# A change to a kernel

A Trainium2 kernel in raw Bass. Each change is traced through the code before it is run; then its result is given, and at the end why.

## The inputs

From the reference program:

~~~python
D_MODEL = 1024
BATCH = 1
SEQ = 512
DEPTH = 2
D_MIX = D_MODEL
SSD_HEADS = 8
SSD_HEAD_DIM = 64
SSD_WIDTH = SSD_HEADS * SSD_HEAD_DIM
SSD_GROUPS = 2
SSD_STATE = 128
SSD_CONV = 4
SSD_CHUNK = 128
SSD_CONV_DIM = SSD_WIDTH + 2 * SSD_GROUPS * SSD_STATE
MLA_HEADS = 4
MLA_Q_LORA = 256
MLA_KV_LORA = 128
MLA_NOPE = 64
MLA_ROPE = 32
MLA_V = 64
MLA_QK = MLA_NOPE + MLA_ROPE
MLA_WIDTH = MLA_HEADS * MLA_V
ROPE_BASE = 10000.0
MOBA_HEADS = 4
MOBA_HEAD_DIM = 64
MOBA_WIDTH = MOBA_HEADS * MOBA_HEAD_DIM
MOBA_BLOCK = 256
MOBA_TOPK = 3
Q_BLOCK = 128
REL_BUCKETS = 32
REL_MAX_DIST = 128
N_EXPERTS = 16
N_EXPERT_GROUPS = 4
EXPERTS_PER_GROUP = N_EXPERTS // N_EXPERT_GROUPS
TOPK_GROUPS = 1
TOPK_EXPERTS = 2
D_EXPERT = 512
EPS = 1e-6
IN_SIZES = (SSD_WIDTH, SSD_CONV_DIM, SSD_HEADS, MLA_Q_LORA, MLA_KV_LORA, MLA_ROPE, MOBA_WIDTH, MOBA_WIDTH, MOBA_WIDTH)
N_IN = sum(IN_SIZES)
kernel_name = "hybrid_ssd_mla_moba_moe_block"
~~~

The reference program's inputs, by name, type and shape:

~~~text
x: float32 [1, 512, 1024]
c: float32 [1, 1024]
ada_w: float32 [2, 1024, 6144]
ada_b: float32 [2, 6144]
norm_mix_g: float32 [2, 1024]
norm_ffn_g: float32 [2, 1024]
w_in: float32 [2, 1024, 2728]
ssd_conv_w: float32 [2, 4, 1024]
ssd_conv_b: float32 [2, 1024]
ssd_dt_bias: float32 [2, 8]
ssd_a_log: float32 [2, 8]
ssd_d: float32 [2, 8]
ssd_norm_g: float32 [2, 512]
mla_q_norm_g: float32 [2, 256]
mla_w_uq: float32 [2, 256, 384]
mla_kv_norm_g: float32 [2, 128]
mla_w_ukv: float32 [2, 128, 512]
mla_q_gain: float32 [2, 96]
mla_k_gain: float32 [2, 96]
mla_out_g: float32 [2, 256]
moba_q_gain: float32 [2, 64]
moba_k_gain: float32 [2, 64]
moba_out_g: float32 [2, 256]
rel_bias: float32 [32, 4]
w_out: float32 [2, 1024, 1024]
router_w: float32 [1024, 16]
router_bias: float32 [16]
moe_w_gate: float32 [2, 16, 1024, 512]
moe_w_up: float32 [2, 16, 1024, 512]
moe_w_down: float32 [2, 16, 512, 1024]
~~~

## The kernel

This version passes the check below. Parts that the changes do not touch are left out, as marked.

~~~python
from contextlib import ExitStack
import numpy as np
import concourse.bass as bass
from concourse import mybir
F32 = mybir.dt.float32
F32R = mybir.dt.float32r
I32 = mybir.dt.int32
ACT = mybir.ActivationFunctionType
ALU = mybir.AluOpType
AX = mybir.AxisListType
P = 128
S, D, DEPTH = 512, 1024, 2
T = S // P
# ... lines 14 to 20 left out
NT = 24
# ... lines 22 to 75 left out
        self.eng, self.sem, self.n = eng, sem, 0
# ... lines 77 to 80 left out
def trunk(nc, A, out, cpack, bucket_oh, relv, hf_rows, y_rows, mod_rows):
    ctx = ExitStack()
    address = {}
    def sb(name, shape, dt=F32):
        address[name] = -(-nc.sbuf_base // 32) * 32
        return ctx.enter_context(nc.sbuf_tensor(name, shape, dt))
    sems = []
    def sem(name):
        sems.append(ctx.enter_context(nc.semaphore(name)))
        return sems[-1]
# ... lines 91 to 104 left out
    pos_i = sb("pos_i", [P, 2, T], I32)
# ... lines 106 to 170 left out
    chosen = view(0, 2 * T, D)
# ... lines 172 to 189 left out
    IN_ORDER = (3, 1, 2, 0, 4, 5)
    yL = view(6816, KD, S, of=work_r)
    out_hi = [biasm_r[:, :, :].rearrange("p a b -> p (a b)")] + [view(n, 2048, of=work_r) for n in (17600, 12288, 14336)]
    def hi_chunk(j, k):
        _, a0, _, buf = next(h for h in hi_parts if h[0] == j and h[1] <= k < h[2])
# ... lines 195 to 261 left out
    zero_wr = sem("further_rows_zeroed")
# ... lines 263 to 299 left out
    bm_cp = sem("b_rows_and_cb_copied")
    xde_dn = sem("xdt_done")
    seg_dn = sem("decay_difference_done")
    seg_ex = sem("decay_exponential_done")
    m_dn = sem("ssd_scores_done")
    yd_ps = sem("y_diag_in_psum")
    yo_ps = sem("y_off_in_psum")
    yo_used = sem("y_off_scaled")
    st_ps = sem("state_in_psum")
    h_dn = sem("state_updated")
    xd_dn = sem("skip_product_done")
    y_dn = sem("ssd_chunk_done")
    ysq = sem("ssd_squares_summed")
    xrs = sem("x_rstd_done")
    crs = sem("latent_rstd_done")
    yrs = sem("mixer_rstd_done")
    hss = sem("head_squares_summed")
    hrs = sem("head_rstd_done")
    qkv_ps = sem("mla_qkv_in_psum")
    qkv_ev = sem("mla_qkv_copied")
    kr_dn = sem("rope_done")
    stg = sem("head_staged")
    qk_ps = sem("qk_transposed")
    q_sb = sem("q_columns_out")
    k_sb = sem("k_columns_out")
    s_ps = sem("scores_in_psum")
    s_sb = sem("scores_biased_and_max")
    p_dn = sem("probs_done")
    pt_ps = sem("probs_transposed")
    pt_ev = sem("probs_columns_out")
    pv_ps = sem("pv_in_psum")
    o_dn = sem("head_output_done")
    yss = sem("mixer_squares_summed")
    yn = sem("mixer_normed")
    yn_ssd = sem("ssd_and_moba_normed")
    yc_ps = sem("mixer_transposed")
    yc_hi = sem("mixer_columns_high_out")
    yc_ev = sem("mixer_columns_out")
    out_w_hi = sem("w_out_high_done")
    out_w_lo = sem("w_out_low_done")
    hf_wr = sem("ffn_rows_stored")
    rt_ps = sem("router_in_psum")
    rt_ex = sem("router_exp_done")
    rt_rows = sem("router_rows_in_psum")
    both_dn = sem("choice_done")
    cmp_dn = sem("comparisons_done")
    rk_ps = sem("ranks_in_psum")
    pos_dn = sem("positions_done")
    sel_dn = sem("slot_selectors_done")
    tab_ps = sem("slot_table_in_psum")
    tab_sb = sem("slot_table_out")
    gat = [sem(f"tokens_gathered{n}") for n in range(2)]
    xt_ps = sem("expert_tokens_transposed")
    xt_ev = sem("expert_tokens_columns_out")
    xl_dn = sem("expert_tokens_low_done")
    w_hi = sem("weights_high_done")
    w_lo = sem("weights_low_done")
    d_hi = sem("down_weights_high_done")
    d_lo = sem("down_weights_low_done")
    hl_lo = sem("hidden_columns_low_done")
    gu_ps = sem("gate_up_in_psum")
    sil = sem("gate_silu_done")
    hid_dn = sem("hidden_done")
    ht_ps = sem("hidden_transposed")
    ht_ev = sem("hidden_columns_out")
    y_ps = sem("expert_out_in_psum")
    y_ev = sem("expert_out_scaled")
    yw = [sem(f"expert_out_stored{n}") for n in range(2)]
    turn = sem("further_tile_turn")
    ov_w = sem("further_weights_loaded")
    ov_g = sem("further_tokens_gathered")
    ov_xp = sem("further_tokens_transposed")
    ov_xe = sem("further_tokens_out")
    ov_gu = sem("further_gate_up_in_psum")
    ov_si = sem("further_silu_done")
    ov_hd = sem("further_hidden_done")
    ov_hp = sem("further_hidden_transposed")
    ov_he = sem("further_hidden_out")
    ov_yp = sem("further_out_in_psum")
    ov_ye = sem("further_out_scaled")
# ... lines 380 to 390 stand in the diff
        src = A["ada_w"][0:1, :, 512 * b:512 * b + 512].rearrange("l (k p) n -> p (l k) n", p=P)
        sp.dma_start(start_bufs[b].rearrange("p (k n) -> p k n", k=KD), src).then_inc(first_ada_ld[b], 16)
    def load_first_in(sp, layer):
        b, w = IN_ORDER[0], min(512, NIN - 512 * IN_ORDER[0])
        src = A["w_in"][bass.ds(layer, 1), :, 512 * b:512 * b + w].rearrange("l (k p) n -> p (l k) n", p=P)
        sp.dma_start(slots[1][:, 0:KD * w].rearrange("p (k n) -> p k n", k=KD), src
                     ).then_inc(next_in0, 16)
    def load_mix_gain(sp, layer):
        sp.dma_start(gain[:], A["norm_mix_g"][bass.ds(layer, 1)].broadcast_to([P, D])).then_inc(next_g, 16)
    first_raw, first_lo = slots[1], slots_r[1]
    first_hi = view(8192, 4096, of=work_r)
    def first_in_hi(a):
        a.wait_ge(next_in0, 16)
        for half in range(2):
            cols = slice(2048 * half, 2048 * half + 2048)
            a.activation(first_hi[:, cols], first_raw[:, cols], ACT.Copy).then_inc(in_w_hi, 1)
    def first_in_lo(v, half, highs):
        cols = slice(2048 * half, 2048 * half + 2048)
        v.wait_ge(in_w_hi, highs + half + 1)
        v.tensor_tensor(first_lo[:, cols], first_raw[:, cols], first_hi[:, cols].bitcast(F32), ALU.subtract
                        ).then_inc(in_w_lo, 1)
    def mix_gain(v):
        v.wait_ge(next_g, 16)
        v.scalar_tensor_tensor(mod[:, D:2 * D], mod[:, D:2 * D], 1.0, gain[:], ALU.add, ALU.mult)
    start_acc = [view(16384 + 512 * j, 512) for j in range(2)]
    one_hot = work[0:33, 12288:12932]
    bias_rows = view(13312, MH, 640)
    with nc.Block() as block:
        @block.sync
        def _(sp):
            sp.dma_start(cst[:], cpack).then_inc(par, 16)
            sp.dma_start(one_hot, bucket_oh).then_inc(slot_ld[2], 16)
            sp.dma_start(prow[0:KD, :], A["c"].rearrange("a (k p) -> (a k) p", p=P)).then_inc(modb_ld, 16)
            first_ada(sp, 0)
            first_ada(sp, 1)
            sp.dma_start(sml[0:32, 0:4], A["rel_bias"]).then_inc(gain_ld, 16)
            sp.dma_start(mod[:, 0:2 * D], A["ada_b"][0:1, 0:2 * D].broadcast_to([P, 2 * D])).then_inc(next_b, 16)
            first_ada(sp, 2)
            first_ada(sp, 3)
            load_mix_gain(sp, 0)
            load_first_in(sp, 0)
            sp.dma_start(x[:], A["x"].rearrange("a (t p) d -> p (a t) d", p=P)).then_inc(slot_ld[0], 16)
            sp.dma_start(rw[:], A["router_w"].rearrange("(p k) e -> p k e", p=P)).then_inc(slot_ld[0], 16)
            sp.dma_start(rbias[:], A["router_bias"].rearrange("(a e) -> a e", a=1).broadcast_to([P, NE])
                         ).then_inc(slot_ld[0], 16)
            sp.wait_ge(ach, 6)
            sp.dma_start(relv, bias_rows).then_inc(slot_ld[1], 16)
            sp.wait_ge(slot_ld[1], 16)
            sp.wait_ge(slot_ld[0], 48)
        @block.tensor
        def _(pe):
            def first_ada_block(b, bank):
                pe.wait_ge(first_ada_ld[b], 16)
                w = start_bufs[b].rearrange("p (k n) -> p k n", k=KD)
                for k in range(KD):
                    mm = pe.matmul(ps[bank][:, :], csil[:, k:k + 1].to_broadcast([P, P]), w[:, k, :],
                                   start=k == 0, stop=k == KD - 1)
                mm.then_inc(ada_ps, 1)
            def first_ada_total(j, bank):
                pe.wait_ge(ada_sm, KD * (j + 1))
                pe.matmul(ps[bank][:, :], ones, start_acc[j], start=True, stop=True).then_inc(ada_ps, 1)
            pe.wait_ge(par, 16)
            pe.wait_ge(modb_ld, 16)
            pe.transpose(ps[5][:, 0:KD], prow[0:KD, :], cst[0:KD, C_ID:C_ID + KD]).then_inc(acc_ps, 1)
            pe.wait_ge(ach, 1)
            first_ada_block(0, 6)
            pe.wait_ge(gain_ld, 16)
            pe.wait_ge(vch, 1)
            for h in range(MH):
                w = sml[0:33, h:h + 1].to_broadcast([33, P])
                pe.matmul(ps[h][:, :], w, one_hot[:, 0:512], start=True, stop=True)
                pe.matmul(ps[4][:, P * h:P * h + P], w, one_hot[:, 512:640], start=True, stop=True).then_inc(acc_ps, 1)
            first_ada_total(0, 7)
            first_ada_block(2, 5)
            pe.wait_ge(ach, 3)
            first_ada_total(1, 0)
        @block.vector
        def _(v):
            def first_ada_sum(j, b):
                acc, w = start_acc[j], start_bufs[b].rearrange("p (k n) -> p k n", k=KD)
                v.wait_ge(first_ada_ld[b], 16)
                for k in range(KD):
                    if k:
                        v.wait_ge(ada_sm, KD * j + k)
                        ins = v.scalar_tensor_tensor(acc, w[:, k, :], csil[:, k:k + 1], acc, ALU.mult, ALU.add)
                    else:
                        ins = v.tensor_scalar(acc, w[:, 0, :], csil[:, 0:1], None, ALU.mult)
                    ins.then_inc(ada_sm, 1)
            def first_ada_out(n, b, bank):
                v.wait_ge(ada_ps, n + 1)
                m_ = mod[:, 512 * b:512 * b + 512]
                v.tensor_tensor(m_, ps[bank][:, :], m_, ALU.add).then_inc(g_used, 1)
            v.wait_ge(slot_ld[2], 16)
            v.wait_ge(gain_ld, 16)
            v.tensor_copy(sml[32:33, 0:4], work[32:33, 12928:12932]).then_inc(vch, 1)
            v.wait_ge(par, 16)
            v.tensor_copy(ident16, ident)
            v.tensor_copy(negt16, negt)
            v.wait_ge(ach, 1)
            first_ada_sum(0, 1)
            v.wait_ge(next_b, 16)
            first_ada_out(0, 0, 6)
            first_ada_out(1, 1, 7)
            first_ada_sum(1, 3)
            first_ada_out(2, 2, 5)
            first_ada_out(3, 3, 0)
            v.wait_ge(g_used, 4)
            mix_gain(v)
            first_in_lo(v, 0, 0)
            first_in_lo(v, 1, 0)
        @block.scalar
        def _(a):
            a.wait_ge(acc_ps, 1)
            a.activation(csil[:], ps[5][:, 0:KD], ACT.Silu).then_inc(ach, 1)
            for h in range(MH):
                a.wait_ge(acc_ps, h + 2)
                a.activation(bias_rows[:, h, 0:512], ps[h][:, :], ACT.Copy).then_inc(ach, 1)
            a.activation(bias_rows[:, :, 512:640], ps[4][:, :].rearrange("p (h n) -> p h n", h=MH), ACT.Copy
                         ).then_inc(ach, 1)
            first_in_hi(a)
    nc.all_engine_barrier(sems_to_clear=all_sems)
# ... lines 512 to 570 left out
    with nc.Fori(0, DEPTH) as L:
        def at_layer(ap, names="a n"):
            return ap[bass.ds(L, 1)]
        with nc.Block() as block:
            def load_in(engine, i):
                b, w = IN_ORDER[i], in_width[IN_ORDER[i]]
                src = A["w_in"][bass.ds(L, 1), :, 512 * b:512 * b + w].rearrange("l (k p) n -> p (l k) n", p=P)
                engine.dma_start(slots[RING["in", b]][:, 0:KD * w].rearrange("p (k n) -> p k n", k=KD), src
                                 ).then_inc(slot_ld[RING["in", b]], 16)
            @block.sync
            def _(sp):
                def load_out(b):
                    sp.wait_ge(*read_by_pe("in", IN_ORDER[4 + b]))
                    src = A["w_out"][bass.ds(L, 1), :, 512 * b:512 * b + 512].rearrange("l (k p) n -> p (l k) n", p=P)
                    sp.dma_start(slots[RING["out", b]].rearrange("p (k n) -> p k n", k=KD), src
                                 ).then_inc(slot_ld[RING["out", b]], 16)
                def load_mla():
                    slot, loaded = slots[RING["mla", 0]], slot_ld[RING["mla", 0]]
                    src = A["mla_w_uq"][bass.ds(L, 1)].rearrange("l (k p) n -> p (l k) n", p=P)
                    sp.dma_start(slot[:, 0:768].rearrange("p (k n) -> p k n", k=2), src).then_inc(loaded, 16)
                    src = A["mla_w_ukv"][bass.ds(L, 1)].rearrange("l p n -> p (l n)")
                    sp.dma_start(slot[:, 768:1280], src).then_inc(loaded, 16)
                def load_ada(m, half):
                    layer, b = ada_block(m, L)
                    buf, loaded, _ = ada_piece(m, half)
                    src = A["ada_w"][bass.ds(layer, 1), 512 * half:512 * half + 512, 512 * b:512 * b + 512]
                    sp.dma_start(buf.rearrange("p (k n) -> p k n", k=4), src.rearrange("l (k p) n -> p (l k) n", p=P)
                                 ).then_inc(loaded, 16)
                def load_ada_bias(j, loaded):
                    layer, b = ada_block(4 * j, L)
                    src = A["ada_b"][bass.ds(layer, 1), 512 * b:512 * b + 2048].rearrange("l (r n) -> (l r) n", r=4)
                    sp.dma_start(ada_rows(j)[0:P:32, :], src).then_inc(loaded, 16)
                def load_bias(n):
                    src = bass.AP(tensor=relv.tensor, offset=relv.offset + 640 * 2 * n + P - 1,
# ... lines 605 to 607 left out
                rows = [(A["ssd_conv_w"][bass.ds(L, 1)].rearrange("l k (f p) -> (l k f) p", p=P), 0, 32, P),
                        (A["ssd_conv_b"][bass.ds(L, 1)].rearrange("l (f p) -> (l f) p", p=P), 32, 8, P),
                        (A["mla_q_norm_g"][bass.ds(L, 1)].rearrange("l (f p) -> (l f) p", p=P), 40, 2, P),
                        (A["mla_kv_norm_g"][bass.ds(L, 1)].rearrange("l (f p) -> (l f) p", p=P), 42, 1, P),
                        (A["ssd_norm_g"][bass.ds(L, 1)].rearrange("l (f p) -> (l f) p", p=P), 43, 4, P),
                        (A["mla_out_g"][bass.ds(L, 1)].rearrange("l (f p) -> (l f) p", p=P), 47, 2, P),
                        (A["moba_out_g"][bass.ds(L, 1)].rearrange("l (f p) -> (l f) p", p=P), 49, 2, P),
                        (A["mla_q_gain"][bass.ds(L, 1)], 51, 1, DQ), (A["mla_k_gain"][bass.ds(L, 1)], 52, 1, DQ),
                        (A["moba_q_gain"][bass.ds(L, 1)], 53, 1, HP), (A["moba_k_gain"][bass.ds(L, 1)], 54, 1, HP)]
                for src, r0, nr, w in rows:
                    sp.dma_start(prow[r0:r0 + nr, 0:w], src).then_inc(par, 16)
                for n, name in enumerate(("ssd_dt_bias", "ssd_a_log", "ssd_d")):
                    sp.dma_start(hpar[:, n, :], A[name][bass.ds(L, 1)].broadcast_to([P, NH])).then_inc(par, 16)
# ... lines 621 to 655 left out
                sp.dma_start(mod[:, 2 * D:4 * D], mod_rows[bass.ds(L, 1), 2 * D:4 * D].broadcast_to([P, 2 * D])
                             ).then_inc(modb_ld, 16)
                sp.wait_ge(pv_ps, 8 * T)
                sp.dma_start(mod[:, 4 * D:], mod_rows[bass.ds(L, 1), 4 * D:].broadcast_to([P, 2 * D])).then_inc(modb_ld, 16)
# ... lines 660 to 662 left out
                def load_expert(n, j, number):
                    w, k = ((w_gate, KD), (w_up, KD), (w_down, 4))[j]
                    sp.dma_start(slots[n].rearrange("p (k n) -> p k n", k=k),
                                 w[bass.ds(L * NE + number, 1)].rearrange("o p k n -> p (o k) n")
# ... lines 667 to 670 left out
                sp.dma_start(gain[:], A["norm_ffn_g"][bass.ds(L, 1)].broadcast_to([P, D])).then_inc(gain_ld, 16)
# ... lines 672 to 698 left out
                load_first_in(sp, (L + 1) % DEPTH)
                sp.dma_start(mod[:, 0:2 * D], mod_rows[bass.ds(L + 1, 1), 0:2 * D].broadcast_to([P, 2 * D])
                             ).then_inc(next_b, 16)
                sp.wait_ge(y_ps, 2 * (NTL - 1))
                load_mix_gain(sp, (L + 1) % DEPTH)
                sp.wait_ge(next_b, 16)
                nov = sp.value_load(ctl[0:1, 0:1], min_val=0, max_val=NOV)
                with sp.If(nov > 1):
                    with sp.Fori(0, NOV - 1) as i:
                        with sp.If(nov > i + 1):
                            sp.wait_ge(turn, i + 1)
                            eid = sp.value_load(ctl[0:1, bass.ds(i + 2, 1)], min_val=0, max_val=NE - 1)
                            for j, (w, k) in enumerate(((w_gate, KD), (w_up, KD), (w_down, 4))):
                                sp.dma_start(FURTHER[j].rearrange("p (k n) -> p k n", k=k),
                                             w[bass.ds(L * NE + eid, 1)].rearrange("o p k n -> p (o k) n")
                                             ).then_inc(ov_w, 16)
            @block.tensor
            def _(pe):
# ... lines 717 to 752 left out
                def keep_warm(count):
                    for _ in range(count):
# ... lines 755 to 758 left out
                for i, b in enumerate(IN_ORDER):
                    wd = in_width[b]
                    w_parts = [in_part(b, half) for half in range(2)]
                    for t in range(T):
# ... lines 763 to 766 left out
                        for k in range(KD):
# ... lines 768 to 771 left out
                            _, lo, hi = (ap.rearrange("p (k n) -> p k n", k=4)[:, k % 4, :] for ap in w_parts[k // 4])
# ... lines 773 to 1019 left out
                def out_products(b, t, ks, opens=False, closes=False):
                    n = group_no[("out", b, t)]
                    for k in ks:
                        if t == 0 and k % 4 in (0, 2):
                            pe.wait_ge(out_w_lo, 2 * b + k // 4 + 1)
                        _, lo, hi = (ap.rearrange("p (k n) -> p k n", k=4)[:, k % 4, :] for ap in out_part(b, k // 4))
# ... lines 1026 to 1084 left out
                def gate_up(e, odd, first=False):
                    pe.wait_ge(xl_dn, 2 * e + 2)
                    if not first:
# ... lines 1088 to 1102 left out
                def down(e, odd, first=False):
# ... lines 1104 to 1106 left out
                    if not first:
# ... lines 1108 to 1126 left out
                gate_up(0, 0, first=True)
                turn_x(1, 1)
                turn_h(0)
                for e in range(1, NTL):
# ... lines 1131 to 1133 left out
                    down(e - 1, (e - 1) % 2, first=e == 1)
# ... lines 1135 to 1141 left out
                with pe.If(nov > 1):
                    pe.wait_ge(y_ev, 2 * NTL)
                    with pe.Fori(0, NOV - 1) as i:
                        with pe.If(nov > i + 1):
# ... lines 1146 to 1178 left out
            @block.scalar
            def _(a):
# ... lines 1181 to 1187 left out
                def in_weights_hi(i):
                    if i:
                        a.wait_ge(*in_loaded(IN_ORDER[i]))
                    for half in range(2):
                        raw, _, hi = in_part(IN_ORDER[i], half)
# ... lines 1193 to 1328 left out
                def out_weights_hi(b, half):
                    if half == 0:
                        a.wait_ge(*out_loaded(b))
                    raw, _, hi = out_part(b, half)
# ... lines 1333 to 1410 left out
                def weights_hi(e, odd, parts, first=False):
                    for m in parts:
                        j, k0, k1, buf = hi_parts[m]
                        if m % 2 == 0:
                            a.wait_ge(*expert_loaded(e, odd, j))
                            if not first:
# ... lines 1417 to 1419 left out
                for t in range(T):
# ... lines 1421 to 1423 left out
                    if t == T - 2:
                        weights_hi(0, 0, (0,), first=True)
# ... lines 1426 to 1431 left out
                weights_hi(0, 0, (1, 2, 3), first=True)
# ... lines 1433 to 1437 left out
                def silu(e, first=False):
                    a.wait_ge(gu_ps, 2 * e + 1)
                    if not first:
# ... lines 1441 to 1455 left out
                def expert_turn(e, odd, first=False):
                    silu(e, first)
# ... lines 1458 to 1463 left out
                for e in range(NTL - 1):
                    expert_turn(e, e % 2, first=e == 0)
# ... lines 1466 to 1472 left out
                with a.If(nov > 1):
                    with a.Fori(0, NOV - 1) as i:
                        with a.If(nov > i + 1):
# ... lines 1476 to 1483 left out
            @block.vector
            def _(v):
# ... lines 1486 to 1541 left out
                def mixer_rows(combine):
                    g_ = mod[:, D:2 * D]
                    def chosen_added(t, j):
                        if combine:
                            if j == 0:
                                v.wait_ge(cg[t], 32)
                            else:
                                v.wait_ge(vch, step.n)
                            ins = v.scalar_tensor_tensor(x[:, t, :], chosen[:, 2 * t + j, :], w12[:, j, t:t + 1],
# ... lines 1551 to 1600 left out
                with v.If(L > 0):
                    mixer_rows(True)
                vch1 = step.n
                with v.If(L < 1):
# ... lines 1605 to 1947 left out
                v.tensor_copy(pos_i[:].rearrange("p a t -> p (a t)"), pf).then_inc(pos_dn, 1)
# ... lines 1949 to 1968 left out
                def hidden(e, first=False):
                    v.wait_ge(sil, e + 1)
                    v.wait_ge(gu_ps, 2 * e + 2)
                    if not first:
                        v.wait_ge(ht_ps, e)
                    v.tensor_tensor(hid, ps[1][:, :], sg, ALU.mult).then_inc(hid_dn, 1)
                def y_out(e, odd, first=False, halves=(0, 1)):
                    if not first:
# ... lines 1977 to 1980 left out
                                        gf[:, 512 * b:512 * b + 512], ALU.mult).then_inc(y_ev, 1)
                def x_low(e):
                    for j in range(2):
                        v.wait_ge(xt_ev, 2 * e + (1 + j))
                        v.tensor_tensor(xeL[:, 4 * j:4 * j + 4, :], ps[2 + j][:, :].rearrange("p (k n) -> p k n", k=4),
                                        xeT_r[:, 4 * j:4 * j + 4, :].bitcast(F32),
                                        ALU.subtract).then_inc(xl_dn, 1)
                def expert_turn(e, odd, first=False):
                    weights_lo(e + 1, 1 - odd, (0, 1))
                    hidden(e, first)
                    x_low(e + 1)
                    weights_lo(e + 1, 1 - odd, (2, 3))
                def hidden_low(e):
                    v.wait_ge(ht_ev, e + 1)
                    v.tensor_tensor(hT_lo, ps[4][:, :].rearrange("p (k n) -> p k n", k=4), hT_r.bitcast(F32),
                                    ALU.subtract).then_inc(hl_lo, 1)
                def down_lo(e, odd, parts=(0, 1, 2)):
                    for m in parts:
                        k0, k1, buf = down_high(e)[m]
                        v.wait_ge(d_hi, 3 * e + (m + 1))
                        cols = slice(1024 * k0, 1024 * k1)
                        v.tensor_tensor(slots_r[3 * odd + 2][:, cols], slots[3 * odd + 2][:, cols], buf.bitcast(F32),
                                        ALU.subtract).then_inc(d_lo, 1)
                weights_lo(0, 0, (1,))
                x_low(0)
                weights_lo(0, 0, (2, 3))
                for e in range(NTL - 1):
                    expert_turn(e, e % 2, first=e == 0)
                    if e:
                        y_out(e - 1, (e - 1) % 2, first=e <= 2)
                    hidden_low(e)
                    down_lo(e, e % 2)
                v.wait_ge(pos_dn, 2)
                nov = v.value_load(ctl[0:1, 0:1], min_val=0, max_val=NOV)
                def slot_tokens(n):
                    v.tensor_tensor(over_hot, bc(cst[:, C_IOTA:C_IOTA + P].unsqueeze(1), T, P),
                                    bc(over_tok[:, n, :].unsqueeze(2), T, P), ALU.is_equal)
                def add_by_token(n, b, t):
                    x_ = x[:, t, 512 * b:512 * b + 512]
                    return v.scalar_tensor_tensor(x_, ps[2 * t + b][:, :], over_w[:, t, n:n + 1], x_, ALU.mult, ALU.add)
                hidden(NTL - 1)
                v.wait_ge(hid_dn, NTL)
                slot_tokens(0)
                down_lo(NTL - 1, (NTL - 1) % 2, (0, 1))
                y_out(NTL - 2, (NTL - 2) % 2)
                down_lo(NTL - 1, (NTL - 1) % 2, (2,))
                hidden_low(NTL - 1)
                e = NTL - 1
                first_in_lo(v, 0, 2 * (len(IN_ORDER) - 1))
                y_out(e, e % 2, halves=(0,))
                first_in_lo(v, 1, 2 * (len(IN_ORDER) - 1))
                y_out(e, e % 2, halves=(1,))
                v.wait_ge(next_b, 16)
                mix_gain(v)
                with v.If(nov > 1):
                    for n in range(1, NOV):
                        with v.If(nov > n):
                            for b in range(2):
                                for t in range(T):
                                    v.wait_ge(cb_ps, 2 * T * (n - 1) + T * b + t + 1)
                                    ins = add_by_token(n - 1, b, t)
                            ins.then_inc(ov_x, 1)
                            v.wait_ge(ov_si, n)
                            v.tensor_tensor(hid, ps[1][:, :], sg, ALU.mult).then_inc(ov_hd, 1)
                            v.wait_ge(ov_hd, n)
                            slot_tokens(n)
                            v.wait_ge(ov_x, n)
                            v.tensor_copy(over_w[:, :, 0:1], over_w[:, :, n:n + 1])
                            v.wait_ge(ov_yp, n)
                            v.tensor_tensor(ysb[:, 0, 0:512], ps[6][:, :], gf[:, 0:512], ALU.mult)
                            v.tensor_tensor(ysb[:, 0, 512:1024], ps[7][:, :], gf[:, 512:1024], ALU.mult).then_inc(ov_ye, 1)
                            v.wait_ge(cb_ps, 2 * T * (n + 1))
                for b in range(2):
                    for t in range(T):
                        v.wait_ge(cb_ps, T * b + t + 1)
                        add_by_token(0, b, t)
            @block.gpsimd
            def _(g):
                step = Counted(g, gch)
                def rstd(dst, src, width, done):
# ... lines 2061 to 2072 stand in the diff
                step(g.memset(zeros, 0.0))
                y3_ = y_rows.rearrange("(p n) d -> p n d", n=NT)[:, NE:NT, :]
                g.dma_start(y3_.rearrange("p n (b m) -> p (n b) m", b=2),
                            zeros.unsqueeze(1).to_broadcast([P, 2 * (NT - NE), 512])).then_inc(zero_wr, 16)
                def store_ada_rows(j):
                    layer, b = (L, 4 + 4 * j) if j < 2 else (L + 1, 0)
                    g.wait_ge(ada_row, 4 * (j + 1))
                    dst = mod_rows[bass.ds(layer, 1), 512 * b:512 * b + 2048].rearrange("l (r n) -> (l r) n", r=4)
                    g.dma_start(dst, ada_rows(j)[0:P:32, :]).then_inc(row_st[j], 16)
                store_ada_rows(0)
                g.wait_ge(c_ss, 2 * T)
                rstd(rs_c[:, 0:4], ss_c[:, 0:4], 256, crs)
                rstd(rs_c[:, 4:8], ss_c[:, 4:8], 128, crs)
                g.wait_ge(hss, 1)
                rstd(rs_h[:, 32:64], ss_h[:, 32:64], HP, hrs)
                def skip(c):
                    g.wait_ge(xs_cp, c + 1)
                    if c > 0:
                        g.wait_ge(y_dn, c)
                    else:
                        g.wait_ge(h_ps, 2 * T)
                        g.wait_ge(par, 14 * 16)
                    g.tensor_tensor(xd.rearrange("p (h n) -> p h n", h=NH), xs[:, c % 2, :].rearrange("p (h n) -> p h n", h=NH),
                                    hpar[:, 2, :].unsqueeze(2).to_broadcast([P, NH, HP]), ALU.mult).then_inc(xd_dn, 1)
                kr = proj[:, :, KR0:KR0 + DR]
                def times_rstd(dst, src, rstd_, n):
                    return g.tensor_tensor(dst, src, rstd_.to_broadcast([P, T, n]), ALU.mult)
                def stage(h):
                    if h in (2, 3, 6, 7):
                        g.wait_ge(qk_ps, 2 * h - 2)
                    q3, k3 = staged(h)
                    hd = HEADS[h]
                    hh = hd % MH
                    c0 = 0 if hd < MH else 32
                    rq = rs_h[:, c0:c0 + 16].rearrange("p (t h) -> p t h", t=T)[:, :, hh:hh + 1]
                    rk_ = rs_h[:, c0 + 16:c0 + 32].rearrange("p (t h) -> p t h", t=T)[:, :, hh:hh + 1]
                    if hd < MH:
                        if hd == 0:
                            g.wait_ge(hrs, 2)
                        step(times_rstd(q3, qrow[:, :, DQ * hh:DQ * hh + DQ], rq, DQ))
                        step(times_rstd(k3[:, :, 0:DN], kv[:, :, 128 * hh:128 * hh + DN], rk_, DN))
                        times_rstd(k3[:, :, DN:DQ], kr, rk_, DR).then_inc(stg, 1)
                    else:
                        step(times_rstd(q3[:, :, 0:HP], proj[:, :, MQ0 + HP * hh:MQ0 + HP * hh + HP], rq, HP))
                        times_rstd(k3[:, :, 0:HP], proj[:, :, MK0 + HP * hh:MK0 + HP * hh + HP], rk_, HP).then_inc(stg, 1)
                    g.wait_ge(stg, h + 1)
                def y_norm(c, gr):
                    y_ = proj[:, c, 256 * gr:256 * gr + 256]
                    g.tensor_scalar(y_, y_, rs_y[:, 2 * c + gr:2 * c + gr + 1], None, ALU.mult).then_inc(yn_ssd, 1)
                    g.wait_ge(yn_ssd, 2 * c + gr + 1)
                cos = cst[:, C_COS:C_COS + 64].rearrange("p (t n) -> p t n", t=T)
                sin = cst[:, C_SIN:C_SIN + 64].rearrange("p (t n) -> p t n", t=T)
                def rope(h):
                    src = qrow[:, :, DQ * h + DN:DQ * h + DQ] if h < MH else proj[:, :, KR0:KR0 + DR]
                    x1, x2 = src[:, :, 0:16], src[:, :, 16:32]
                    ta, tb, tc, td = (rtmp[:, k, 64 * h:64 * h + 64].rearrange("p (t n) -> p t n", t=T) for k in range(4))
                    g.tensor_tensor(ta, x1, cos, ALU.mult).then_inc(gch, 1)
                    g.tensor_tensor(tb, x2, sin, ALU.mult).then_inc(gch, 1)
                    g.tensor_tensor(tc, x1, sin, ALU.mult).then_inc(gch, 1)
                    g.tensor_tensor(td, x2, cos, ALU.mult).then_inc(gch, 1)
                    step.n += 4
                    g.wait_ge(gch, step.n)
                    step(g.tensor_tensor(x1, ta, tb, ALU.subtract))
                    ins = g.tensor_tensor(x2, tc, td, ALU.add)
                    if h < MH:
                        step(ins)
                    else:
                        ins.then_inc(kr_dn, 1)
                g.wait_ge(hrs, 1)
                g.wait_ge(*ada_added(NEARLY - 2, 1))
                stage(0)
                store_ada_rows(1)
                skip(0)
                stage(1)
                g.wait_ge(qkv_ev, 2 * T)
                rope(0)
                rope(1)
                skip(1)
                rope(2)
                rope(3)
                rope(4)
                stage(2)
                skip(2)
                g.wait_ge(hss, 2)
                rstd(rs_h[:, 0:32], ss_h[:, 0:32], DQ, hrs)
                stage(3)
                skip(3)
                stage(4)
                g.wait_ge(y_dn, T)
                stage(5)
                g.wait_ge(ysq, 8)
                rstd(rs_y[:, 0:8], ss_y[:, 0:8], 256, yrs)
                g.wait_ge(yrs, 1)
                for n in range(4):
                    y_norm(n // 2, n % 2)
                stage(6)
                for n in range(4, 8):
                    y_norm(n // 2, n % 2)
                stage(7)
                g.wait_ge(yss, T)
                rstd(rs_y[:, 12:16], ss_y[:, 12:16], 256, yrs)
                g.wait_ge(yrs, 2)
                for t in range(T):
                    y_ = proj[:, t, MQ0:MQ0 + 256]
                    g.tensor_scalar(y_, y_, rs_y[:, 12 + t:13 + t], None, ALU.mult).then_inc(yn_ssd, 1)
                g.wait_ge(yss, 2 * T)
                rstd(rs_y[:, 8:12], ss_y[:, 8:12], 256, yrs)
                store_ada_rows(2)
                hf = hf_rows.rearrange("(t p) d -> t p d", p=P)
                for t in range(T):
                    g.wait_ge(xss, T + t + 1)
                    rstd(rs_x[:, t:t + 1], ss_x[:, t:t + 1], D, xrs)
                    g.wait_ge(hrow_dn, T + 2 * (t + 1))
                    g.dma_start(hf[t], h_row(T, t)).then_inc(hf_wr, 16)
                g.wait_ge(hf_wr, 16 * T)
                g.wait_ge(tab_sb, 1)
                def gather(dst, col, sem_):
                    g.indirect_dma_start(out=dst, out_offset=None, in_=hf_rows,
                                         in_offset=bass.IndirectOffsetOnAxis(ap=col, axis=0)).then_inc(sem_, 16)
                yv = y_rows.rearrange("(p n) d -> n p d", n=NT)
                for e in range(NE + 4):
                    if e < NTL:
                        if e >= 2:
                            g.wait_ge(xt_ps, 2 * e - 2)
                        if e == NE:
                            g.wait_ge(tab_sb, 2)
                        gather(xg[:, e % 2, :], slot_idx[:, e:e + 1], gat[e % 2])
                    if e >= 4:
                        g.wait_ge(y_ev, 2 * (e - 4) + 2)
                        g.dma_start(yv[e - 4], ysb[:, e % 2, :]).then_inc(yw[e % 2], 16)
                g.wait_ge(pos_dn, 2)
                nov = g.value_load(ctl[0:1, 0:1], min_val=0, max_val=NOV)
                g.wait_ge(row_st[2], 16)
                g.wait_ge(xt_ev, 2 * NTL)
                g.wait_ge(gu_ps, 2 * (NTL - 1))
                with g.If(nov > 1):
                    g.wait_ge(y_ps, 2 * NTL)
                    g.memset(turn_mark[:], 0).then_inc(turn, 1)
                    for i in range(1, NOV):
                        with g.If(nov > i):
                            gather(xg[:, 1, :], slot_idx[:, NE + i:NE + i + 1], ov_g)
                            g.wait_ge(ov_ye, i)
# ... lines 2215 to 2225 stand in the diff
                v.wait_ge(cg[t], 32)
                v.scalar_tensor_tensor(x[:, t, :], chosen[:, 2 * t, :], w12[:, 0, t:t + 1], x[:, t, :], ALU.mult, ALU.add
                                       ).then_inc(vch, 1)
                v.wait_ge(vch, t + 1)
                v.scalar_tensor_tensor(x[:, t, :], chosen[:, 2 * t + 1, :], w12[:, 1, t:t + 1], x[:, t, :],
                                       ALU.mult, ALU.add).then_inc(cdn, 1)
        @block.sync
        def _(sp):
            for t in range(T):
                sp.wait_ge(cdn, t + 1)
                sp.dma_start(out[0, P * t:P * t + P, :], x[:, t, :]).then_inc(par, 16)
            sp.wait_ge(par, 16 * T)
    ctx.close()
_INS = ["x", "c", "ada_w", "ada_b", "norm_mix_g", "norm_ffn_g", "w_in", "ssd_conv_w", "ssd_conv_b", "ssd_dt_bias",
        "ssd_a_log", "ssd_d", "ssd_norm_g", "mla_q_norm_g", "mla_w_uq", "mla_kv_norm_g", "mla_w_ukv", "mla_q_gain",
        "mla_k_gain", "mla_out_g", "moba_q_gain", "moba_k_gain", "moba_out_g", "rel_bias", "w_out", "router_w",
        "router_bias", "moe_w_gate", "moe_w_up", "moe_w_down"]
def kernel(**inputs):
    import concourse.bacc as _bacc
    from concourse.bass_utils import run_bass_kernel_spmd as _run
    nc = _bacc.Bacc("TRN2", target_bir_lowering=False, num_devices=1)
    arrays, aps = {}, {}
    for name in _INS:
        a = np.ascontiguousarray(inputs[name])
        arrays[f"in_{name}"] = a
        aps[name] = nc.dram_tensor(f"in_{name}", a.shape, mybir.dt.from_np(a.dtype), kind="ExternalInput").ap()
    cpack, bucket_oh = shape_constants()
    arrays["shape_constants"], arrays["bucket_one_hot"] = cpack, bucket_oh
    cp = nc.dram_tensor("shape_constants", cpack.shape, F32, kind="ExternalInput").ap()
    bo = nc.dram_tensor("bucket_one_hot", bucket_oh.shape, F32, kind="ExternalInput").ap()
    out = nc.dram_tensor("out", (1, S, D), F32, kind="ExternalOutput").ap()
    relv = nc.dram_tensor("bias_by_distance", (P, MH, 640), F32, kind="Internal").ap()
    hf_rows = nc.dram_tensor("ffn_rows", (S, D), F32, kind="Internal").ap()
    y_rows = nc.dram_tensor("expert_rows", (P * NT, D), F32, kind="Internal").ap()
    mod_rows = nc.dram_tensor("modulation_rows", (DEPTH + 1, 6 * D), F32, kind="Internal").ap()
    trunk(nc, aps, out, cp, bo, relv, hf_rows, y_rows, mod_rows)
    r = _run(nc, [arrays], core_ids=[0])
    return r.results[0]["out"]
~~~

## The check

Each version is built for the chip and then run in the instruction-level simulator with its race detector on. The run must end, and the outputs must be finite and agree with the reference within bounds. A version can fail by a data race, a semaphore race, a deadlock, NaN or inf, wrong values, a read of memory that it has not written, or a refusal by the build. The simulator fills memory that was never written with NaN and refuses most reads of bytes that still belong to an earlier tile.

## Change 1, to the kernel above

~~~diff
--- before.py
+++ after.py
@@ -380,11 +380,10 @@
     ov_x = sem("further_tiles_added")
     cb_ps = sem("over_tile_by_token_in_psum")
     cdn = sem("token_tile_combined")
+    cg = [sem(f"choices_gathered{n}") for n in range(T)]
     first, last = sems[0].num, sems[-1].num
     assert last - first == len(sems) - 1
-    cg = [sem(f"choices_gathered{n}") for n in range(T)]
-    all_sems = range(first, sems[-1].num + 1)
-    assert all_sems[-1] - first == len(sems) - 1
+    all_sems = range(first, last + 1)
     start_bufs = [slots[3], slots[4], actT[:, :, :].rearrange("p a b -> p (a b)"), slots[2]]
     FURTHER = (slots[0], actT[:, :, :].rearrange("p a b -> p (a b)"), slots[2])
     def first_ada(sp, b):
@@ -2061,12 +2060,14 @@
                     step(g.tensor_scalar(dst, src, 1.0 / width, EPS, ALU.mult, ALU.add))
                     g.tensor_tensor(dst, dst, cst[:, C_HALF:C_HALF + 1].to_broadcast(list(dst.shape)), ALU.pow
                                     ).then_inc(done, 1)
-                def gather_chosen():
+                def gather_chosen(t, j):
+                    g.indirect_dma_start(out=chosen[:, 2 * t + j, :], out_offset=None, in_=y_rows,
+                                         in_offset=bass.IndirectOffsetOnAxis(ap=pos_i[:, j, t:t + 1], axis=0)
+                                         ).then_inc(cg[t], 16)
+                with g.If(L > 0):
                     for t in range(T):
                         for j in range(2):
-                            g.indirect_dma_start(out=chosen[:, 2 * t + j, :], out_offset=None, in_=y_rows,
-                                                 in_offset=bass.IndirectOffsetOnAxis(ap=pos_i[:, j, t:t + 1], axis=0)
-                                                 ).then_inc(cg[t], 16)
+                            gather_chosen(t, j)
                 for t in range(T):
                     g.wait_ge(xss, t + 1)
                     rstd(rs_x[:, t:t + 1], ss_x[:, t:t + 1], D, xrs)
@@ -2215,11 +2216,16 @@
                             g.memset(turn_mark[:], 0).then_inc(turn, 1)
                 g.wait_ge(yw[0], 8 * NE)
                 g.wait_ge(yw[1], 8 * NE)
-                g.sem_clear(range(cg[0].num, cg[-1].num + 1))
-                g.dma_reset(range(first, cg[-1].num + 1))
-                gather_chosen()
+                g.dma_reset(range(first, last + 1))
         nc.all_engine_barrier(sems_to_clear=range(first, last + 1))
     with nc.Block() as block:
+        @block.gpsimd
+        def _(g):
+            for t in range(T):
+                for j in range(2):
+                    g.indirect_dma_start(out=chosen[:, 2 * t + j, :], out_offset=None, in_=y_rows,
+                                         in_offset=bass.IndirectOffsetOnAxis(ap=pos_i[:, j, t:t + 1], axis=0)
+                                         ).then_inc(cg[t], 16)
         @block.vector
         def _(v):
             for t in range(T):
~~~

### Trace

1. Hunks in order.
   - Hunk a: `cg` (four semaphores, T = 512 // 128 = 4) is now created before `first, last = sems[0].num, sems[-1].num`. `last` therefore becomes the number of `cg[3]`, and `all_sems` becomes `range(first, last + 1)`.
   - Hunk b: `gather_chosen()` becomes `gather_chosen(t, j)`. It is called eight times inside `with g.If(L > 0):` at the head of the gpsimd stream of the layer. It touches `chosen`, `pos_i`, `y_rows` and `cg[t]`.
   - Hunk c, end of the layer: `sem_clear` over `cg` and the eight gathers are removed, and `dma_reset` now covers `range(first, last + 1)`. The barrier after the layer now also clears `cg`.
   - Hunk d: the final block gains a gpsimd stream with the same eight gathers.

2. Semaphore numbering. The old order took `last` before `cg`, so the loop barrier left `cg` alone, while `all_sems` ran to `sems[-1].num`. The new `last` is taken after `cg`, and `assert last - first == len(sems) - 1` covers the same full list that the second old assertion covered. The set for the start barrier and the set for `dma_reset` are unchanged: both reached `cg[-1]` before. Only the set of the barrier after the layer grows, by four. The count of semaphores is the same, so no new allocation arises.

3. Values of `cg`, trip L = 0. The start barrier leaves 0. `g.If(L > 0)` is not taken, and on the vector engine `with v.If(L > 0): mixer_rows(True)` is not taken either, so neither increments nor waits occur. At the end of the layer `cg` is 0 and the barrier clears it again. In the old code the layer's end raised `cg[t]` to 32, to be met in L = 1.

4. Trip L = 1. The gpsimd engine issues eight gathers; for t = 0, j = 0 and j = 1 each add 16, so `cg[0]` reaches 32 and nothing else increments it. The vector engine meets `v.wait_ge(cg[t], 32)` at j = 0. Could 32 be reached with only one of the two landed? The Trainium skill's DMA page says that only the full increment means all data landed, and that two DMAs on one semaphore make partial values untrustworthy; 32 is the full sum of both, so both have landed. For j = 1 the wait is on `vch`, and the second choice has already landed under the same 32.

5. Does the barrier's clear of `cg` race with an increment or a wait? In L = 1 the vector engine has passed all four `cg[t] >= 32` waits long before it arrives at the barrier, and the increments are exhausted at 32. The clear comes in `nc.all_engine_barrier(sems_to_clear=range(first, last + 1))`, after every engine has arrived. The clear therefore finds no outstanding increment, and the final block begins from 0.

6. The final block. Gathers raise `cg[t]` to 32 again, and the vector engine's `v.wait_ge(cg[t], 32)` stands before both `scalar_tensor_tensor`. If the old 32 had survived, the vector would have read early; step 5's clear excludes that. All four are waited for, the sync stream waits on `cdn` for each t, then on `par` 64. No gather is left in flight at the end.

7. Were the gathers' inputs ready? `y_rows` is written by gpsimd stores: `g.wait_ge(yw[0], 8 * NE)` with NE = 16 is 128, and e from 4 to 19 gives 16 stores, eight per parity, each 16, so 128 each. Those waits remain in place ahead of the layer's end. The rows of further tiles and the zero fill are also written from gpsimd; some of those lines, among them where `zero_wr` is waited for, are left out. The new gathers come later on the same engine than the old ones did, past whatever waits preceded them.

8. `pos_i`. It is written by the vector engine with `v.tensor_copy(pos_i[:]...).then_inc(pos_dn, 1)` in a layer. The new reads come after the barrier, in the next layer or the final block. Can layer 1 rewrite it before the gathers of layer 1 have read it? That rewrite follows the combining in the same vector stream, which follows `cg[t] >= 32`, hence completion of the gathers. `pos_i` has its own `sb` allocation, not a view of `work`, so it persists over the barrier.

9. `chosen = view(0, 2 * T, D)`, 8 × 1024 = 8192 columns of the work area. The staged first weights that run over the boundary use `first_hi = view(8192, 4096, of=work_r)`, starting just past column 8191, so no overlap. Does any early instruction of layer 1 write columns 0..8191 before the gather lands? In the old code the gathers were perhaps already unfenced by the barrier and could still be in flight then. The early writers on omitted lines cannot be checked individually. On gpsimd, the writes that follow, including `g.memset(zeros, 0.0)`, come after `g.wait_ge(xss, t + 1)` for t = 0..3; that count depends on squares of the combined x, hence on `cg`.

10. WAR on `y_rows`: the zero-fill DMA writes tiles NE..NT−1 of `y_rows` in layer 1 after the new gathers are issued. Queue order alone would not order DMAs, as the skill's DMA page says. The path closing this is gathers complete → `cg[t]` 32 → vector combine → squares in `xss` → gpsimd `wait_ge(xss, T)` → memset → DMA. The signalling line for `xss` is omitted, but normalising a row needs the combined row.

11. Could a cycle arise? At L = 1 the gpsimd gathers wait for nothing; the vector waits for `cg`; gpsimd then waits for `xss`. The gathers precede that wait in the gpsimd stream, so the chain has no return edge. At L = 0 both branches are skipped together, since gpsimd and vector test the same `L > 0`.

12. `g.dma_reset(range(first, last + 1))`: is a gpsimd DMA still running? In L = 1 the eight gathers at the head were consumed before `xss`, and the row stores are covered by `row_st[2]` and the `yw` waits. Previously eight gathers followed the reset inside the layer; now nothing follows but the barrier. The reset also precedes the final block's gathers through that barrier. The removed `sem_clear` is replaced by the barrier's wider clear.

13. Legality: each gather is the same `indirect_dma_start` on gpsimd, the engine that the skill names for indirect DMA, with the same operands. Gathers inside a gpsimd `If` exist already in `with g.If(nov > i): gather(...)`. The gathers do not go through `step`, so the `gch` counts are unaffected.

14. Weighing. No fault is found; the change gives a simpler clear. The riskiest new access is the final block's combine of `chosen` on a `cg` that reached 32 already in layer 1, and `all_engine_barrier(sems_to_clear=range(first, last + 1))` with the enlarged `last` closes it. The remaining risk lies in omitted lines that touch the start of the work area. The forecast is a pass.

Verdict before the run: it passes the check (chance of passing: 93 in 100).

### Result

The version passed the check.

## Why change 1 passed

A near version failed with a semaphore race:

~~~text
SemaphoreRace: Pool (I-7437) drains, which waits for semaphore $121 further_rows_zeroed to reach 32, the software DGE's count for the DMAs it queued on it, but the semaphore is at 16 after being decremented or cleared without a dma_reset: on hardware Pool is still waiting (dma_reset the semaphore before clearing it).
~~~

From that version to this one:

~~~diff
--- before.py
+++ after.py
@@ -2217,4 +2217,5 @@
                 g.wait_ge(yw[0], 8 * NE)
                 g.wait_ge(yw[1], 8 * NE)
+                g.dma_reset(range(first, last + 1))
         nc.all_engine_barrier(sems_to_clear=range(first, last + 1))
     with nc.Block() as block:
~~~

The riskiest place is the end of the layer, where `nc.all_engine_barrier(sems_to_clear=range(first, last + 1))` clears semaphores that software-DGE DMAs on gpsimd have counted up. Clearing alone leaves the DGE's own count standing. `g.dma_reset(range(first, last + 1))`, just before that barrier, keeps it right.

The near version lacks exactly this line. Each layer puts one DMA on `zero_wr` (`further_rows_zeroed`, 16). In the second layer the semaphore, once cleared, climbs to 16 again, while the DGE's count has gone on to 32. The message says that Pool drains, waiting for 32, and gives the rule: "dma_reset the semaphore before clearing it". The rule comes from the message.

The change also moves `cg` ahead of `first, last = sems[0].num, sems[-1].num`, so one range serves both reset and clear, and `cg` is in both. `cg[t]` takes 2 × 16 = 32 in layer 1 and 32 again in the final block. Without the reset its DGE count would likely reach 64 against 32 (not run). The moved gathers themselves are ordered by `v.wait_ge(cg[t], 32)`.

On a chip. No chip run of this version is shown, and a pass in the simulator leaves that open.

The trace in hindsight. A statement in step 7 is false: rows of further tiles are not written to `y_rows` from gpsimd, and no gpsimd line of the layer is left out. That stream's only stores to `y_rows` are the sixteen tiles and the zero fill, and the further tiles reach `x` through `add_by_token`. The stream has no wait on `zero_wr` either, so any such wait is on another engine. Step 12 came closest to the deciding line, but asked only whether a DMA was still running at the reset; it never noticed that the reset must accompany a clear to zero the DGE's own count. Steps 5 and 14 credit the clear alone (step 14: "with the enlarged `last` closes it"), and the near version has that same clear and fails.

The counts hold: 8 stores per parity give 128, `cg[t]` 32, `par` 64. Step 9's words "already unfenced by the barrier" do not hold: the message shows that a Pool drain waits for queued DMAs. Steps 7, 9 and 10 rested on left-out lines; the pass settles their doubts for the simulator only.

To carry over. When a change alters which semaphores a barrier clears in a loop, check that every one counted by gpsimd-issued DMAs is also in a `dma_reset` range before the clear, since clearing the value does not clear the software DGE's count.
